# Pre-split product operands through DRAM, shared PSUM accumulation in the row products, earlier row loads and a reordered final product in the hybrid block kernel

A Trainium2 kernel in Tile, reviewed for correctness before it was run.

## The reference

~~~python
import jax, jax.numpy as jnp
from jax import lax
import numpy as np
D_MODEL = 1024
BATCH = 1
SEQ = 2048
DEPTH = 1
CONV_WIDTH = 3
CONV_DIM = D_MODEL
CONV_GROUPS = 8
SGU_DIM = D_MODEL
SGU_HEADS = 8
SGU_HEAD_DIM = SGU_DIM // SGU_HEADS
CHUNK = 128
N_BRANCHES = 2
D_FF = 4 * D_MODEL
IN_COLS = 3 * CONV_DIM + 2 * SGU_DIM + N_BRANCHES * D_MODEL
EPS = 1e-6
kernel_name = "hybrid_shortconv_chunked_sgu_block"
SPLIT_POINTS = [
    CONV_DIM,
    2 * CONV_DIM,
    3 * CONV_DIM,
    3 * CONV_DIM + SGU_DIM,
    3 * CONV_DIM + 2 * SGU_DIM,
    3 * CONV_DIM + 2 * SGU_DIM + D_MODEL,
]
def rms_norm(x, g):
    xf = x.astype(jnp.float32)
    y = xf * lax.rsqrt(jnp.mean(xf * xf, axis=-1, keepdims=True) + EPS)
    return (y * g.astype(jnp.float32)).astype(x.dtype)
def layer_norm(x, g, b):
    xf = x.astype(jnp.float32)
    mu = jnp.mean(xf, axis=-1, keepdims=True)
    xc = xf - mu
    var = jnp.mean(xc * xc, axis=-1, keepdims=True)
    y = xc * lax.rsqrt(var + EPS) * g.astype(jnp.float32) + b.astype(jnp.float32)
    return y.astype(x.dtype)
def causal_depthwise_conv(z, w):
    seq = z.shape[1]
    zp = jnp.pad(z, ((0, 0), (CONV_WIDTH - 1, 0), (0, 0)))
    y = w[0] * zp[:, 0:seq]
    for k in range(1, CONV_WIDTH):
        y = y + w[k] * zp[:, k:k + seq]
    return y
def chunked_spatial_gating(u, v, w_s, b_s, ln_g, ln_b):
    bsz, seq, _ = v.shape
    n_chunks = seq // CHUNK
    vn = layer_norm(v, ln_g, ln_b).reshape(bsz, n_chunks, CHUNK, SGU_HEADS, SGU_HEAD_DIM)
    causal_mask = jnp.tril(jnp.ones((CHUNK, CHUNK), dtype=w_s.dtype))
    mixed = jnp.einsum('hts,bnshd->bnthd', w_s * causal_mask, vn)
    mixed = mixed + jnp.transpose(b_s)[None, None, :, :, None]
    return u * mixed.reshape(bsz, seq, SGU_DIM)
def setup_inputs(seed: int = 0) -> dict:
    key = jax.random.key(seed)
    ks = jax.random.split(key, 14)
    f32 = jnp.float32
    x = jax.random.normal(ks[0], (BATCH, SEQ, D_MODEL), f32)
    norm_mix = 1.0 + 0.02 * jax.random.normal(ks[1], (DEPTH, D_MODEL), f32)
    w_in = jax.random.normal(ks[2], (DEPTH, D_MODEL, IN_COLS), f32) * D_MODEL ** -0.5
    conv_w = jax.random.normal(ks[3], (DEPTH, CONV_WIDTH, CONV_DIM), f32) * CONV_WIDTH ** -0.5
    sgu_w = jax.random.normal(ks[4], (DEPTH, SGU_HEADS, CHUNK, CHUNK), f32) * CHUNK ** -0.5
    sgu_b = 1.0 + 0.02 * jax.random.normal(ks[5], (DEPTH, SGU_HEADS, CHUNK), f32)
    sgu_ln_g = 1.0 + 0.02 * jax.random.normal(ks[6], (DEPTH, SGU_DIM), f32)
    sgu_ln_b = 0.02 * jax.random.normal(ks[7], (DEPTH, SGU_DIM), f32)
    w_out = jax.random.normal(ks[8], (DEPTH, D_MODEL, D_MODEL), f32) * D_MODEL ** -0.5
    norm_mlp = 1.0 + 0.02 * jax.random.normal(ks[9], (DEPTH, D_MODEL), f32)
    w_ff1 = jax.random.normal(ks[10], (DEPTH, D_MODEL, D_FF), f32) * D_MODEL ** -0.5
    w_ff2 = jax.random.normal(ks[11], (DEPTH, D_FF, D_MODEL), f32) * D_FF ** -0.5
    final_norm = 1.0 + 0.02 * jax.random.normal(ks[12], (D_MODEL,), f32)
    return {
        "x": x, "norm_mix": norm_mix, "w_in": w_in, "conv_w": conv_w,
        "sgu_w": sgu_w, "sgu_b": sgu_b, "sgu_ln_g": sgu_ln_g, "sgu_ln_b": sgu_ln_b,
        "w_out": w_out, "norm_mlp": norm_mlp, "w_ff1": w_ff1, "w_ff2": w_ff2,
        "final_norm": final_norm,
    }
def reference(x, norm_mix, w_in, conv_w, sgu_w, sgu_b, sgu_ln_g, sgu_ln_b,
              w_out, norm_mlp, w_ff1, w_ff2, final_norm):
    for l in range(DEPTH):
        h = rms_norm(x, norm_mix[l])
        proj = jnp.einsum('bsd,dc->bsc', h, w_in[l])
        c_gate, b_gate, a_in, u, v, g_a, g_b = jnp.split(proj, SPLIT_POINTS, axis=-1)
        y_a = b_gate * causal_depthwise_conv(c_gate * a_in, conv_w[l])
        y_b = chunked_spatial_gating(jax.nn.gelu(u), jax.nn.gelu(v), sgu_w[l], sgu_b[l],
                                     sgu_ln_g[l], sgu_ln_b[l])
        merged = jax.nn.sigmoid(g_a) * y_a + jax.nn.sigmoid(g_b) * y_b
        x = x + jnp.einsum('bsd,de->bse', merged, w_out[l])
        h = rms_norm(x, norm_mlp[l])
        hid = jnp.square(jax.nn.relu(jnp.einsum('bsd,df->bsf', h, w_ff1[l])))
        x = x + jnp.einsum('bsf,fd->bsd', hid, w_ff2[l])
    return rms_norm(x, final_norm)
_first_inputs = setup_inputs
def setup_inputs(seed=0):
    import zlib
    import numpy as np
    out = dict(_first_inputs(seed))
    spreads = {}
    factors = {'norm_mix': 2.697,
     'sgu_b': 35.988,
     'sgu_ln_g': 52.123,
     'sgu_ln_b': 54.375,
     'norm_mlp': 12.8,
     'final_norm': 8.237}
    for name, (base, spread) in spreads.items():
        noise = np.random.default_rng([zlib.crc32(name.encode()), seed]).standard_normal(out[name].shape)
        drawn = base * np.exp(spread * noise) if base else spread * noise
        out[name] = __import__('jax').numpy.asarray(drawn.astype(out[name].dtype))
    for name, factor in factors.items():
        out[name] = (out[name] * factor).astype(out[name].dtype)
    return out
_narrow_inputs = setup_inputs
def setup_inputs(seed=0):
    out = dict(_narrow_inputs(seed))
    wider = {'sgu_b': 3.86, 'sgu_ln_g': 4.08, 'sgu_ln_b': 4.08, 'final_norm': 3.21}
    for name, times in wider.items():
        mean = out[name].mean()
        out[name] = (mean + times * (out[name] - mean)).astype(out[name].dtype)
    return out
_drawn_inputs = setup_inputs
def setup_inputs(seed=0):
    import zlib
    import numpy as np
    out = dict(_drawn_inputs(seed))
    spreads = {}
    factors = {}
    for name, (base, spread) in spreads.items():
        noise = np.random.default_rng([zlib.crc32(name.encode()), seed]).standard_normal(out[name].shape)
        drawn = base * np.exp(spread * noise) if base else spread * noise
        out[name] = __import__('jax').numpy.asarray(drawn.astype(out[name].dtype))
    for name, factor in factors.items():
        out[name] = (out[name] * factor).astype(out[name].dtype)
    return out
~~~

## The kernel before

This version passed the check below.

~~~python
from contextlib import ExitStack
import concourse.bass as bass
import concourse.tile as tile
from concourse import mybir
from concourse.masks import make_identity
from concourse._compat import with_exitstack
F32 = mybir.dt.float32
F32R = mybir.dt.float32r
BF16 = mybir.dt.bfloat16
AF = mybir.ActivationFunctionType
ALU = mybir.AluOpType
P = 128
D = 1024
KT = D // P
EPS = 1e-6
HB = 512
BLK = 2 * HB
CH = HB // P
WARM = 20
NF = 32
NPAIR = NF // 2
ORDER = "1674253"
GROUP = {"1": "b", "6": "b", "7": "b", "4": "b", "2": "d", "5": "c", "3": "c"}
ROW_ORDER = "1265734"
QUARTER = {"2": (0, 0), "3": (0, 1), "4": (1, 0), "5": (1, 1)}
ROW_QUARTERS = {
    "1": ((0, 0),), "2": ((0, 0),), "6": ((0, 1),), "5": ((1, 1), (0, 1)),
    "7": ((1, 1),), "3": ((0, 1),), "4": ((1, 0),),
}
C_SEG, B_SEG, A_SEG, U_SEG, V_SEG, GA_SEG, GB_SEG = range(7)
G_MIX, G_MLP, G_CONV, G_LN = 0, 1, 2, 5
@with_exitstack
def hybrid_block_kernel(
    ctx: ExitStack,
    tc: tile.TileContext,
    x: bass.AP,
    norm_mix: bass.AP,
    w_in: bass.AP,
    conv_w: bass.AP,
    sgu_w: bass.AP,
    sgu_b: bass.AP,
    sgu_ln_g: bass.AP,
    sgu_ln_b: bass.AP,
    w_out: bass.AP,
    norm_mlp: bass.AP,
    w_ff1: bass.AP,
    w_ff2: bass.AP,
    final_norm: bass.AP,
    out: bass.AP,
):
    nc = tc.nc
    x, out = x[0], out[0]
    w_in, w_out, w_ff1, w_ff2 = w_in[0], w_out[0], w_ff1[0], w_ff2[0]
    S = x.shape[0]
    NBLK = S // BLK
    H = sgu_w.shape[1]
    lo, hi = slice(0, HB), slice(HB, D)
    def pool(name, bufs, **kw):
        return ctx.enter_context(tc.tile_pool(name=name, bufs=bufs, reuse_waits="tile", **kw))
    const = pool("const", 1)
    stat = pool("stat", 12)
    psum = ctx.enter_context(tc.tile_pool(name="psum", bufs=8, space=bass.MemoryType.PSUM))
    hold = pool("hold", 1)
    wunit = pool("wunit", 4)
    rawq = pool("rawq", 9)
    half = pool("half", 8)
    big = pool("big", 12)
    count = [0]
    def nm(s):
        count[0] += 1
        return f"{s}_{count[0]}"
    def slot(dt=F32):
        return big.tile([P, D], dt, tag="big", name=nm("big"))
    def hf(dt=F32):
        return half.tile([P, HB], dt, tag="hf", name=nm("hf"))
    def rq():
        return rawq.tile([P, HB], F32, tag="rq", name=nm("rq"))
    def wtile():
        return wunit.tile([P, 2, HB], F32R, tag="wu", name=nm("wu"))
    def bank():
        return psum.tile([P, HB], F32, tag="ps", name=nm("ps"))
    def small(n):
        return stat.tile([P, n], F32, tag=f"st{n}", name=nm("st"))
    def held(place, dt=F32R):
        shape = [P, 2, CH, HB] if dt == F32R else [P, CH, D]
        return hold.tile(shape, dt, tag=f"hold{place}", name=nm("hold"))
    def add(o, a, b):
        nc.vector.tensor_tensor(o, a, b, ALU.add)
    def sub(o, a, b):
        nc.vector.tensor_tensor(o, a, b, ALU.subtract)
    def mul(o, a, b):
        nc.vector.tensor_tensor(o, a, b, ALU.mult)
    def copy(o, a):
        nc.scalar.activation(o, a, AF.Copy)
    def split(h, l, src):
        copy(h, src)
        sub(l, src, h.bitcast(F32))
    def split_new(src):
        u = wtile()
        split(u[:, 0, :], u[:, 1, :], src)
        return u
    def passes(ps, stat_of, mov_of, first, last, goes_on=False):
        for n, (a, b) in enumerate(((0, 0), (0, 1), (1, 0))):
            nc.tensor.matmul(
                ps,
                lhsT=stat_of(a),
                rhs=mov_of(b),
                start=first and n == 0,
                stop=last and n == 2,
                skip_group_check=goes_on,
            )
    ident = const.tile([P, P], F32, name="ident")
    make_identity(nc, ident)
    mhalf = const.tile([P, 1], F32, name="mhalf")
    nc.gpsimd.memset(mhalf, -0.5)
    junk = const.tile([P, D], BF16, name="junk")
    vecs = const.tile([P, 6 * KT], F32, name="vecs")
    zt = const.tile([P, 2, 2 + BLK], F32, name="zt")
    tails = const.tile([P, KT, 2], F32, name="tails")
    def dram(name, shape):
        return tc.dram_tile(shape, F32, name=name)
    blocks = range(NBLK)
    x1d = [[dram(f"x1d{b}_{i}", [P, D]) for i in range(2 * CH)] for b in blocks]
    h1d = [{p: dram(f"h1d{b}_{p}", [P, CH, HB]) for p in ORDER + "x"} for b in blocks]
    h2d = [{p: dram(f"h2d{b}_{p}", [P, CH, HB]) for p in ORDER} for b in blocks]
    mixd = [[dram(f"mixd{b}_{h}", [P, BLK]) for h in range(H)] for b in blocks]
    md = [{p: dram(f"md{b}_{p}", [P, CH, HB]) for p in ORDER} for b in blocks]
    hidd = [{p: dram(f"hidd{b}_{p}", [P, NPAIR, HB]) for p in ORDER} for b in blocks]
    sgd = [dram(f"sgd{i}", [P, D]) for i in range(3)]
    def vec(row, k):
        return vecs[:, row * KT + k : row * KT + k + 1]
    def load_vecs():
        rows = const.tile([6 * KT, P], F32, name="vec_rows")
        for n, v in ((G_MIX, norm_mix[0]), (G_MLP, norm_mlp[0]), (G_LN, sgu_ln_g[0])):
            nc.sync.dma_start(
                out=rows[n * KT : (n + 1) * KT, :], in_=v.rearrange("(k p) -> k p", p=P)
            )
        nc.sync.dma_start(
            out=rows[G_CONV * KT : (G_CONV + 3) * KT, :],
            in_=conv_w[0].rearrange("w (k p) -> (w k) p", p=P),
        )
        ps = bank()
        nc.tensor.transpose(ps[:, : 6 * KT], rows, ident[: 6 * KT, : 6 * KT])
        nc.vector.tensor_copy(vecs, ps[:, : 6 * KT])
    def rstd_of(ssq):
        v = small(1)
        nc.vector.tensor_scalar(v, ssq, 1.0 / D, EPS, ALU.mult, ALU.add)
        r = small(1)
        nc.gpsimd.tensor_tensor(r, v, mhalf, ALU.pow)
        return r
    def rms_row(t):
        ssq = small(1)
        nc.scalar.activation(junk, t, AF.Square, accum_out=ssq)
        nc.vector.tensor_scalar(t, t, rstd_of(ssq), None, ALU.mult)
    def quarter_jobs(row_of, g_row, dst, first_too=False):
        st = {}
        def begin(i):
            t = slot()
            nc.sync.dma_start(out=t, in_=row_of(i))
            rms_row(t)
            st[i] = t
        def turned(i):
            t, a = st.pop(i), slot()
            for k0 in (0, CH):
                ps = bank()
                for k in range(CH):
                    nc.tensor.transpose(
                        ps[:, k * P : (k + 1) * P], t[:, (k0 + k) * P : (k0 + k + 1) * P], ident
                    )
                g = vecs[:, g_row * KT + k0 : g_row * KT + k0 + CH]
                nc.vector.tensor_tensor(
                    a[:, k0 * P : (k0 + CH) * P].rearrange("p (k t) -> p k t", k=CH),
                    ps.rearrange("p (k t) -> p k t", k=CH),
                    g.unsqueeze(2).to_broadcast([P, CH, P]),
                    ALU.mult,
                )
            st["a", i] = a
        def sums(r):
            a1, a2 = st.pop(("a", r)), st.pop(("a", r + CH))
            a11, a12, a21, a22 = a1[:, lo], a1[:, hi], a2[:, lo], a2[:, hi]
            def sink(p, a):
                nc.gpsimd.dma_start(out=dst[p][:, r, :], in_=a)
            sink("1", a11)
            s1, s2, s3, s4 = hf(), hf(), hf(), hf()
            add(s1, a21, a22)
            sub(s2, s1, a11)
            sink("6", s2)
            sub(s3, a11, a21)
            sink("7", s3)
            sink("4", a22)
            sink("2", a12)
            sink("5", s1)
            sub(s4, a12, s2)
            sink("3", s4)
            if first_too:
                sink("x", a21)
        return begin, turned, sums
    def quarters(hq, src, p, place=None):
        parts = []
        def load():
            for q in range(2):
                t = slot()
                r = src[p][:, 2 * q : 2 * q + 2, :]
                nc.sync.dma_start(out=t.rearrange("p (r c) -> p r c", r=2), in_=r)
                parts.append(t)
        def prep():
            t = held(place or p)
            for q, part in enumerate(parts):
                a, b = [
                    t[:, e, :, 2 * q * P : 2 * (q + 1) * P].rearrange("p k (r t) -> p r k t", r=2)
                    for e in range(2)
                ]
                split(a, b, part.rearrange("p (r k t) -> p r k t", r=2, k=CH))
            hq[p] = t
        return load, prep
    def step(load, prep, run):
        return {"load": load, "prep": prep, "run": run, "before": []}
    def nothing():
        pass
    def bring(s, load, prep):
        f, g = s["load"], s["prep"]
        s["load"] = lambda: (load(), f())
        s["prep"] = lambda: (prep(), g())
    def drive(steps, loads_ahead, prep_ahead):
        nl, npre = 0, 0
        for s, st in enumerate(steps):
            while nl < min(len(steps), s + loads_ahead + 1):
                steps[nl]["load"]()
                nl += 1
            while npre < min(len(steps), s + prep_ahead + 1):
                steps[npre]["prep"]()
                npre += 1
            for f in st["before"]:
                f()
            st["run"]()
    def weight_sums(p, raw, st, keep):
        b11, b12, b21, b22 = raw
        if p == "6":
            sub(b11, b12, b11)
            sub(b12, b22, b12)
        if p == "6" or (p == "4" and not keep):
            t = hf()
            sub(t, b22, b11)
            st["t2"] = t
        if p == "4":
            sub(st["t2"], b21, st["t2"])
        return {
            "1": b11, "6": st.get("t2"), "7": b12, "4": st.get("t2"),
            "2": b21, "5": b11, "3": b22,
        }[p]
    def pair_steps(hq, cols, sink):
        raw, units, st = [], {}, {}
        def load():
            for n in range(2):
                for k in range(2):
                    t = rq()
                    src = cols[n][k * HB : (k + 1) * HB, :]
                    nc.sync.dma_start(
                        out=t.rearrange("p (k c) -> p k c", k=CH),
                        in_=src.rearrange("(k p) c -> p k c", p=P),
                    )
                    raw.append(t)
        def prep(p):
            b11, b21, b12, b22 = raw
            units[p] = split_new(weight_sums(p, (b11, b12, b21, b22), st, True))
        def run(p):
            first = p in "125"
            if first:
                st[GROUP[p]] = bank()
            ps = st[GROUP[p]]
            u, h = units.pop(p), hq[p]
            for k in range(CH):
                passes(
                    ps,
                    lambda a: u[:, a, k * P : (k + 1) * P],
                    lambda b: h[:, b, k, :],
                    first and k == 0,
                    k == CH - 1,
                    not first,
                )
            if p in "167":
                st["s" + p] = hf()
                copy(st["s" + p], ps)
            else:
                m, n = QUARTER[p]
                sink(m, n, ps, {"2": st["s1"], "3": st["s6"], "5": st["s7"], "4": None}[p])
        return {
            p: step(load if p == "1" else nothing, lambda p=p: prep(p), lambda p=p: run(p))
            for p in ORDER
        }
    def stagger(pairs):
        place = {}
        for i, pr in enumerate(pairs):
            for n, p in enumerate(ORDER):
                place[7 * i + 2 * n + 1] = pr[p]
        return [place[k] for k in sorted(place)]
    def plus(t, ps, addend):
        if addend is None:
            return ps
        add(t, ps, addend)
        return t
    sg = {}
    def load_sgu():
        wt = slot()
        w3 = wt.rearrange("p (h s) -> p h s", h=H)
        nc.sync.dma_start(out=w3, in_=sgu_w[0].rearrange("h t s -> t h s"))
        mask = rq()[:, :P]
        nc.gpsimd.memset(mask, 1.0)
        nc.gpsimd.affine_select(
            out=mask,
            in_=mask,
            pattern=[[-1, P]],
            compare_op=ALU.is_ge,
            fill=0.0,
            base=0,
            channel_multiplier=1,
        )
        for h in range(H):
            mul(w3[:, h, :], w3[:, h, :], mask)
        sg["w3"] = w3
    def turn_sgu():
        w3 = sg.pop("w3")
        sg["w"] = []
        for q in range(H // 4):
            t = slot(F32R)
            t4 = t.rearrange("p (h a t) -> p h a t", h=4, a=2)
            ps = bank()
            for i in range(4):
                nc.tensor.transpose(ps[:, i * P : (i + 1) * P], w3[:, 4 * q + i, :], ident)
            ps3 = ps.rearrange("p (h t) -> p h t", h=4)
            copy(t4[:, :, 0, :], ps3)
            sub(t4[:, :, 1, :], ps3, t4[:, :, 0, :].bitcast(F32))
            nc.gpsimd.dma_start(out=sgd[q], in_=t.bitcast(F32))
            sg["w"].append(t)
    def sgu_product(h, parts):
        ps = bank()
        for c in range(2):
            o = ps[:, c * 2 * P : (c + 1) * 2 * P]
            r = sg["w"][(h + c) // 4][:, (h + c) % 4 * 2 * P : ((h + c) % 4 + 1) * 2 * P]
            for n, part in enumerate(parts):
                nc.tensor.matmul(o, lhsT=part(h + c), rhs=r, start=n == 0, stop=n == 1)
        return ps.rearrange("p (c a t) -> p c a t", c=2, a=2)
    def sgu_bias():
        lnb, t = slot(), slot()
        nc.sync.dma_start(out=lnb, in_=sgu_ln_b[0].partition_broadcast(P))
        nc.sync.dma_start(out=t, in_=sgu_b[0].rearrange("h t -> (h t)").partition_broadcast(P))
        bh, bl = slot(F32R), slot(F32R)
        split(bh, bl, lnb)
        parts = [lambda g, v=v: v[:, g * P : (g + 1) * P] for v in (bh, bl)]
        for h in range(0, H, 2):
            p4 = sgu_product(h, parts)
            th = t[:, h * P : (h + 2) * P].rearrange("p (c t) -> p c t", c=2)
            add(th, p4[:, :, 0, :], th)
            add(th, p4[:, :, 1, :], th)
        nc.gpsimd.dma_start(out=sgd[2], in_=t)
        sg["bias"] = t
    def reload_sgu():
        sg["w"] = []
        for q in range(2):
            t = slot(F32R)
            nc.sync.dma_start(out=t.bitcast(F32), in_=sgd[q])
            sg["w"].append(t)
        sg["bias"] = slot()
        nc.sync.dma_start(out=sg["bias"], in_=sgd[2])
    def ln_jobs(blk, m, gv, sums):
        st = {}
        def norm(i):
            t = gv[i]
            mu, nmu, ssq = small(1), small(1), small(1)
            add(mu, sums[:, 2 * i : 2 * i + 1], sums[:, 2 * i + 1 : 2 * i + 2])
            nc.vector.tensor_scalar(nmu, mu, -1.0 / D, None, ALU.mult)
            nc.vector.tensor_scalar(t, t, nmu, None, ALU.add)
            nc.scalar.activation(junk, t, AF.Square, accum_out=ssq)
            nc.vector.tensor_scalar(t, t, rstd_of(ssq), None, ALU.mult)
            vh, vl = slot(F32R), slot(F32R)
            split(vh, vl, t)
            gv[i] = None
            st[i] = (vh, vl)
        def mix(i, q):
            vh, vl = st[i]
            t = hf()
            t3 = t.rearrange("p (h t) -> p h t", h=4)
            for c in (0, 2):
                h = 4 * q + c
                parts = [lambda g, v=v: v[:, g * P : (g + 1) * P] for v in (vh, vl)]
                p4 = sgu_product(h, parts)
                for e in range(2):
                    g, o = vec(G_LN, h + e), t3[:, c + e, :]
                    b = sg["bias"][:, (h + e) * P : (h + e + 1) * P]
                    nc.vector.scalar_tensor_tensor(o, p4[:, e, 1, :], g, b, ALU.mult, ALU.add)
                    nc.vector.scalar_tensor_tensor(o, p4[:, e, 0, :], g, o, ALU.mult, ALU.add)
                    c0 = m * HB + i * P
                    nc.gpsimd.dma_start(out=mixd[blk][h + e][:, c0 : c0 + P], in_=o)
            if q == 1:
                st.pop(i)
        return norm, mix
    def v_steps(blk, hq, done):
        steps = []
        for m in range(2):
            st = {}
            for h in range(2):
                for k in range(KT):
                    def load(k=k, h=h, r=[]):
                        t = rq()
                        c0 = V_SEG * D + h * HB
                        nc.sync.dma_start(out=t, in_=w_in[k * P : (k + 1) * P, c0 : c0 + HB])
                        return t
                    box = {}
                    def prep(box=box):
                        box["u"] = split_new(box.pop("raw"))
                    def run(m=m, h=h, k=k, box=box, st=st):
                        if h == 0 and k == 0:
                            st["gv"], st["sums"] = [None] * CH, small(2 * CH)
                        if k == 0:
                            st["banks"] = [bank() for _ in range(CH)]
                        u = box.pop("u")
                        a_of = hq[("12", "x4")[m][k // CH]]
                        for i in range(CH):
                            passes(
                                st["banks"][i],
                                lambda a: a_of[:, a, k % CH, i * P : (i + 1) * P],
                                lambda b: u[:, b, :],
                                k == 0,
                                k == KT - 1,
                            )
                        if k < KT - 1:
                            return
                        for i in range(CH):
                            if h == 0:
                                st["gv"][i] = slot()
                            nc.scalar.activation(
                                st["gv"][i][:, h * HB : (h + 1) * HB],
                                st["banks"][i],
                                AF.Gelu_apprx_tanh,
                                accum_out=st["sums"][:, 2 * i + h : 2 * i + h + 1],
                            )
                        if h == 1:
                            done(m, st["gv"], st["sums"])
                    steps.append(
                        step(lambda f=load, box=box: box.update(raw=f()), prep, run)
                    )
        return steps
    def in_steps(blk, hq):
        pairs = []
        for j in range(CH):
            st = {}
            def tok(m):
                return slice(m * HB, (m + 1) * HB)
            def ztok(m):
                return slice(2 + m * HB, 2 + (m + 1) * HB)
            def start(j=j, st=st):
                st["cs"] = [slot() for _ in range(2)]
                for n in range(2):
                    if blk == 0:
                        nc.gpsimd.memset(zt[:, n, 0:2], 0.0)
                    else:
                        nc.gpsimd.tensor_copy(zt[:, n, 0:2], tails[:, j + CH * n, :])
            def c_sink(m, n, ps, a, st=st):
                o = st["cs"][n][:, tok(m)]
                if a is None:
                    copy(o, ps)
                else:
                    add(o, ps, a)
            def a_sink(m, n, ps, a, j=j, st=st):
                z, c = zt[:, n, ztok(m)], st["cs"][n][:, tok(m)]
                mul(z, plus(z, ps, a), c)
                if (m, n) == QUARTER[ORDER[-1]]:
                    st.pop("cs")
                    st["y"] = [slot() for _ in range(2)]
                    for e in range(2):
                        y, k = st["y"][e], j + CH * e
                        nc.scalar.activation(
                            y, zt[:, e, 0:BLK], AF.Copy, scale=vec(G_CONV, k)
                        )
                        for w in (1, 2):
                            nc.vector.scalar_tensor_tensor(
                                y, zt[:, e, w : w + BLK], vec(G_CONV + w, k), y, ALU.mult, ALU.add
                            )
                        if blk + 1 < NBLK:
                            nc.gpsimd.tensor_copy(tails[:, k, :], zt[:, e, BLK : BLK + 2])
            def b_sink(m, n, ps, a, st=st):
                y = st["y"][n][:, tok(m)]
                mul(y, y, plus(hf() if a is not None else None, ps, a))
            def gate(act, name, last, m, n, ps, a, j=j, st=st):
                if name == "gate" and name not in st:
                    st[name] = [slot() for _ in range(2)]
                    st["fresh"] = 4
                o = st[name][n][:, tok(m)]
                if name == "gate" and st["fresh"]:
                    st["fresh"] -= 1
                    nc.scalar.activation(o, plus(o, ps, a), act)
                    return
                t = hf()
                nc.scalar.activation(t, plus(t, ps, a), act)
                mul(o, o, t)
                if last and (m, n) == QUARTER[ORDER[-1]]:
                    finish(j, st)
            def load_mix(j=j, st=st):
                st["mix"] = [slot() for _ in range(2)]
                for n in range(2):
                    nc.gpsimd.dma_start(out=st["mix"][n], in_=mixd[blk][j + CH * n])
            def finish(j, st):
                y1, y2 = st.pop("y")
                for g, m, y in zip(st.pop("gate"), st["mix"], (y1, y2)):
                    mul(g, g, m)
                    add(y, y, g)
                m1, m2 = st.pop("mix")
                a11, a21, a12, a22 = y1[:, lo], y1[:, hi], y2[:, lo], y2[:, hi]
                s1, s2, s3, s4 = m1[:, lo], m1[:, hi], m2[:, lo], m2[:, hi]
                add(s1, a21, a22)
                sub(s3, a11, a21)
                sub(s2, s1, a11)
                sub(s4, a12, s2)
                for p, src in zip(ORDER, (a11, s2, s3, a22, a12, s1, s4)):
                    nc.gpsimd.dma_start(out=md[blk][p][:, j, :], in_=src)
            def u_gate(*a, last, j=j, st=st, gate=gate):
                gate(AF.Gelu_apprx_tanh, "gate", last, *a)
            def ga_gate(*a, last, gate=gate):
                gate(AF.Sigmoid, "y", last, *a)
            def gb_gate(*a, last, gate=gate):
                gate(AF.Sigmoid, "gate", last, *a)
            def with_last(f, last):
                return lambda m, n, ps, a: f(m, n, ps, a, last=last)
            if j % 2 == 0:
                order = [
                    (C_SEG, c_sink), (A_SEG, a_sink), (U_SEG, with_last(u_gate, False)),
                    (B_SEG, b_sink), (GA_SEG, with_last(ga_gate, False)),
                    (GB_SEG, with_last(gb_gate, True)),
                ]
            else:
                order = [
                    (C_SEG, c_sink), (A_SEG, a_sink), (GB_SEG, with_last(gb_gate, False)),
                    (B_SEG, b_sink), (GA_SEG, with_last(ga_gate, False)),
                    (U_SEG, with_last(u_gate, True)),
                ]
            for n, (seg, sink) in enumerate(order):
                cols = [
                    w_in[:, seg * D + (j + CH * e) * P : seg * D + (j + CH * e + 1) * P]
                    for e in range(2)
                ]
                pr = pair_steps(hq, cols, sink)
                if n == 0:
                    pr["4"]["before"].append(start)
                if n == 4:
                    pr["7"]["before"].append(load_mix)
                pairs.append(pr)
        return stagger(pairs)
    def row_steps(a_src, w, rows_of, nk, i0, x1, places, finish):
        wrows, hid, banks, units, hraw = ({}, {}), {}, {}, {}, {}
        np_ = (nk + CH - 1) // CH
        def load(p, n):
            if p in "12":
                e = "12".index(p)
                if n % CH == 0:
                    wrows[e][n // CH] = held(places[e][n // CH], F32)
                r0 = rows_of(i0 + n)[e]
                nc.sync.dma_start(out=wrows[e][n // CH][:, n % CH, :], in_=w[r0 : r0 + P, :])
            t = rq()
            nc.sync.dma_start(out=t, in_=a_src[p][:, i0 + n, :])
            hraw[p, n] = t
        def prep(p, n):
            if n % CH == 0:
                hid[p, n // CH] = held(places[2]())
            h = hid[p, n // CH]
            split(h[:, 0, n % CH, :], h[:, 1, n % CH, :], hraw.pop((p, n)))
            w1 = wrows[0][n // CH][:, n % CH, :]
            raw = (w1[:, lo], w1[:, hi], None, None)
            if p != "1":
                w2 = wrows[1][n // CH][:, n % CH, :]
                raw = raw[:2] + (w2[:, lo], w2[:, hi])
            units[p, n] = split_new(weight_sums(p, raw, {}, False))
        def run(p, n):
            first = p in "1253"
            if n == 0:
                banks[p] = [bank() for _ in range(CH)] if first else banks["1"]
            u = units.pop((p, n))
            h = hid[p, n // CH]
            for r in range(CH):
                passes(
                    banks[p][r],
                    lambda a: h[:, a, n % CH, r * P : (r + 1) * P],
                    lambda b: u[:, b, :],
                    first and n == 0,
                    n == nk - 1,
                    not first,
                )
            if n < nk - 1:
                return
            for r in range(CH):
                for m, c in ROW_QUARTERS[p]:
                    t = x1[r + m * CH][:, c * HB : (c + 1) * HB]
                    add(t, banks[p][r], t)
                    if p in "2734":
                        finish(r + m * CH, c)
        return [
            step(
                lambda p=p, n=n: load(p, n),
                lambda p=p, n=n: prep(p, n),
                lambda p=p, n=n: run(p, n),
            )
            for p in ROW_ORDER
            for n in range(nk)
        ]
    def rows_in(x1, src, m, place=None):
        t = None if place is None else held(place, F32)
        for i in range(CH):
            x1[m * CH + i] = slot() if t is None else t[:, i, :]
            nc.sync.dma_start(out=x1[m * CH + i], in_=src(m * CH + i))
    def rotate(names):
        k = [0]
        def nxt():
            k[0] += 1
            return names[(k[0] - 1) % len(names)]
        return nxt
    def out_steps(blk, w_at, nxt, rows_at):
        x1, halves = [None] * (2 * CH), set()
        def finish(i, h):
            if (i, 1 - h) in halves:
                nc.gpsimd.dma_start(out=x1d[blk][i], in_=x1[i])
                x1[i] = None
            halves.add((i, h))
        steps = row_steps(
            md[blk], w_out, lambda i: (i * P, (i + CH) * P), CH, 0, x1, (w_at[0], w_at[1], nxt), finish
        )
        r0 = blk * BLK
        for m in range(2):
            steps[(1, 6)[m]]["before"].append(
                lambda m=m: rows_in(
                    x1, lambda i: x[r0 + i * P : r0 + (i + 1) * P, :], m, rows_at[m]
                )
            )
        return steps
    def ff1_steps(blk, hq):
        def one(i):
            st = {}
            def sink(m, n, ps, a):
                if not st:
                    st["m"] = [slot(), slot()]
                t = st["m"][n][:, m * HB : (m + 1) * HB]
                nc.scalar.activation(t, plus(t, ps, a), AF.Relu)
                nc.scalar.activation(t, t, AF.Square)
                if (m, n) != QUARTER[ORDER[-1]]:
                    return
                m1, m2 = st["m"]
                a11, a21, a12, a22 = m1[:, lo], m1[:, hi], m2[:, lo], m2[:, hi]
                s12, s34 = slot(), slot()
                s1, s2, s3, s4 = s12[:, lo], s12[:, hi], s34[:, lo], s34[:, hi]
                add(s1, a21, a22)
                sub(s3, a11, a21)
                sub(s2, s1, a11)
                sub(s4, a12, s2)
                for p, src in zip(ORDER, (a11, s2, s3, a22, a12, s1, s4)):
                    nc.gpsimd.dma_start(out=hidd[blk][p][:, i, :], in_=src)
            return sink
        return stagger(
            [
                pair_steps(
                    hq, [w_ff1[:, (2 * i + n) * P : (2 * i + n + 1) * P] for n in range(2)], one(i)
                )
                for i in range(NPAIR)
            ]
        )
    def ff2_steps(blk, nxt):
        x1, fs = [None] * (2 * CH), {}
        sums = {}
        def finish(i, h):
            if not sums:
                sums["t"] = small(2 * CH)
                sums["fin"] = slot()
                nc.sync.dma_start(out=sums["fin"], in_=final_norm.partition_broadcast(P))
            fin = sums["fin"]
            t = x1[i]
            th = t[:, h * HB : (h + 1) * HB]
            ssq = small(1)
            nc.scalar.activation(junk[:, :HB], th, AF.Square, accum_out=ssq)
            mul_fin = lambda: mul(th, th, fin[:, h * HB : (h + 1) * HB])
            if i not in fs:
                fs[i] = sums["t"][:, i : i + 1]
                nc.vector.tensor_scalar(fs[i], ssq, 1.0 / D, EPS, ALU.mult, ALU.add)
                mul_fin()
                return
            v, r = small(1), small(1)
            nc.vector.scalar_tensor_tensor(v, ssq, 1.0 / D, fs[i], ALU.mult, ALU.add)
            nc.gpsimd.tensor_tensor(r, v, mhalf, ALU.pow)
            mul_fin()
            r0 = blk * BLK + i * P
            nc.scalar.activation(t[:, lo], t[:, lo], AF.Copy, scale=r)
            nc.scalar.dma_start(out=out[r0 : r0 + P, lo], in_=t[:, lo])
            nc.vector.tensor_scalar(t[:, hi], t[:, hi], r, None, ALU.mult)
            nc.scalar.dma_start(out=out[r0 : r0 + P, hi], in_=t[:, hi])
        steps = []
        for chunk in range(2):
            nk = NPAIR // 2
            steps += row_steps(
                hidd[blk],
                w_ff2,
                lambda i: (2 * i * P, (2 * i + 1) * P),
                nk,
                chunk * nk,
                x1,
                ("14", "25", nxt),
                finish if chunk == 1 else lambda i, h: None,
            )
        for m in range(2):
            steps[(4, 12)[m]]["before"].append(
                lambda m=m: rows_in(x1, lambda i: x1d[blk][i], m)
            )
        return steps
    wz = wtile()
    nc.vector.memset(wz.bitcast(F32), 0.0)
    ps = bank()
    for _ in range(WARM):
        nc.tensor.matmul(ps, lhsT=wz[:, 0, :P], rhs=wz[:, 0, :], start=True, stop=True)
    hqs = [{} for _ in blocks]
    h0, first = hqs[0], {}
    def first_rows(m):
        t = held("67"[m], F32)
        for i in range(CH):
            r0 = m * HB + i * P
            nc.sync.dma_start(out=t[:, i, :], in_=x[r0 : r0 + P, :])
        first["rows", m] = t
    def first_norm(m):
        for i in range(CH):
            rms_row(first["rows", m][:, i, :])
    def first_turn(m, k):
        t = first["rows", m]
        p = ("12", "x4")[m][k // CH]
        if k % CH == 0:
            h0[p] = held("3" if p == "x" else p)
        ps = bank()
        for i in range(CH):
            nc.tensor.transpose(ps[:, i * P : (i + 1) * P], t[:, i, k * P : (k + 1) * P], ident)
        g = vec(G_MIX, k)
        hh, hl = h0[p][:, 0, k % CH, :], h0[p][:, 1, k % CH, :]
        nc.scalar.activation(hh, ps, AF.Copy, scale=g)
        nc.vector.scalar_tensor_tensor(hl, ps, g, hh.bitcast(F32), ALU.mult, ALU.subtract)
        if m == 0:
            a = hf()
        else:
            if k % 2 == 0:
                first["pair"] = slot()
            a = first["pair"][:, (k % 2) * HB : (k % 2 + 1) * HB]
        nc.scalar.activation(a, ps, AF.Copy, scale=g)
        first[p, k % CH] = a
    def first_sums(k):
        a11, a12, a21, a22 = [first.pop((p, k)) for p in "12x4"]
        add(a22, a21, a22)
        sub(a21, a11, a21)
        sub(a11, a22, a11)
        sub(a12, a12, a11)
        first["4", k] = a12
        for p, a in (("6", a11), ("7", a21), ("5", a22)):
            if k == 0:
                h0[p] = held(p)
            split(h0[p][:, 0, k, :], h0[p][:, 1, k, :], a)
    def first_last():
        h0["3"] = held("3")
        for k in range(CH):
            split(h0["3"][:, 0, k, :], h0["3"][:, 1, k, :], first.pop(("4", k)))
    first_rows(0)
    load_vecs()
    late = {}
    def done(blk):
        def f(m, gv, sums):
            late[blk, m] = ln_jobs(blk, m, gv, sums)
        return f
    def at(steps, n, f):
        steps[n]["before"].append(f)
    def at_jobs(steps, n0, every, lag, jobs):
        begin, turned, sums = jobs
        for n in range(2 * CH):
            i = n // 2 + CH * (n % 2)
            s = n0 + int(n * every)
            at(steps, s, lambda i=i: begin(i))
            at(steps, s + lag, lambda i=i: turned(i))
            if n % 2:
                at(steps, s + lag + 1, lambda r=n // 2: sums(r))
    def at_mixes(steps, n0, every, lag, jobs_of):
        for i in range(CH):
            at(steps, n0 + i * every, lambda i=i: jobs_of()[0](i))
            for q in range(2):
                at(steps, n0 + i * every + lag + q, lambda i=i, q=q: jobs_of()[1](i, q))
    phases = []
    def weave(steps):
        if phases:
            tail, head = phases[-4:], steps[:4]
            phases[-4:] = [f for ab in zip(tail, head) for f in ab]
            phases.extend(steps[4:])
        else:
            phases.extend(steps)
    for blk in blocks:
        hq = hqs[blk]
        v, inn = v_steps(blk, hq, done(blk)), in_steps(blk, hq)
        if blk == 0:
            for k in range(2, KT):
                at(v, k - 1, lambda k=k: first_turn(0, k))
            at(v, 1, lambda: first_rows(1))
            at(v, 2, lambda: load_sgu())
            at(v, 6, lambda: first_norm(1))
            at(v, 7, turn_sgu)
            at(v, 9, sgu_bias)
            for k in range(KT):
                at(v, 10 + k // 2, lambda k=k: first_turn(1, k))
            for k in range(CH):
                at(v, 15 + 3 * k, lambda k=k: first_sums(k))
            at(inn, 4, first_last)
        else:
            at(v, 0, reload_sgu)
            for n, (p, place) in enumerate((("1", None), ("2", None), ("x", "3"), ("4", None))):
                bring(v[n * 4 + (n > 1) * 8], *quarters(hq, h1d[blk], p, place))
            for n, p in enumerate("675"):
                bring(v[19 + 3 * n], *quarters(hq, h1d[blk], p))
            bring(inn[5], *quarters(hq, h1d[blk], "3"))
        at_mixes(v, 17, 3, 4, lambda blk=blk: late[blk, 0])
        at_mixes(inn, 4, 2, 4, lambda blk=blk: late[blk, 1])
        if blk + 1 < NBLK:
            r0 = (blk + 1) * BLK
            jobs = quarter_jobs(
                lambda i, r0=r0: x[r0 + i * P : r0 + (i + 1) * P, :], G_MIX, h1d[blk + 1], True
            )
            at_jobs(inn, 44, 11, 8, jobs)
        weave(v)
        weave(inn)
    def h2_jobs(blk):
        return quarter_jobs(lambda i: x1d[blk][i], G_MLP, h2d[blk])
    hqs = [{} for _ in blocks]
    nxt_g = rotate("673")
    outs = [
        out_steps(0, "16", rotate("7425"), (None, None)),
        out_steps(1, "74", rotate("3162162"), ("5", "3")),
    ]
    ff1s = [ff1_steps(blk, hqs[blk]) for blk in blocks]
    for blk in blocks:
        for n, p in enumerate(ORDER):
            load, prep = quarters(hqs[blk], h2d[blk], p)
            s = ff1s[blk][(0, 1, 2, 3, 4, 6, 8)[n]]
            if blk == 0:
                at(outs[1], min(27, 20 + n), load)
                bring(s, nothing, prep)
            elif n < 2:
                at(ff1s[0], 7 * NPAIR - 10 + n, load)
                bring(s, nothing, prep)
            else:
                bring(s, load, prep)
    begin, turned, sums = h2_jobs(0)
    for n, s in enumerate((8, 9, 10, 11, 16, 17, 18, 19)):
        i = n // 2 + CH * (n % 2)
        at(outs[1], (2, 3, 5, 6, 10, 11, 12, 13)[n], lambda i=i: begin(i))
        at(outs[1], s, lambda i=i: turned(i))
        if n % 2:
            at(outs[1], s, lambda r=n // 2: sums(r))
    at_jobs(ff1s[0], 16, 10, 6, h2_jobs(1))
    for ph in outs + ff1s + [ff2_steps(blk, nxt_g) for blk in blocks]:
        weave(ph)
    first_norm(0)
    for k in range(2):
        first_turn(0, k)
    drive(phases, 8, 3)
_INS = [
    "x", "norm_mix", "w_in", "conv_w", "sgu_w", "sgu_b", "sgu_ln_g", "sgu_ln_b",
    "w_out", "norm_mlp", "w_ff1", "w_ff2", "final_norm",
]
def kernel(**inputs):
    import numpy as _np
    import concourse.bacc as _bacc
    import concourse.tile as _tile
    from concourse.bass_utils import run_bass_kernel_spmd as _run
    nc = _bacc.Bacc(
        "TRN2", target_bir_lowering=False, num_devices=1, dynamic_dma_scratch_size=1024
    )
    arrays, args = {}, []
    for name in _INS:
        a = _np.ascontiguousarray(inputs[name])
        arrays[f"in_{name}_dram"] = a
        args.append(
            nc.dram_tensor(
                f"in_{name}_dram", a.shape, mybir.dt.from_np(a.dtype), kind="ExternalInput"
            ).ap()
        )
    shape = tuple(inputs["x"].shape)
    args.append(nc.dram_tensor("out_dram", shape, F32, kind="ExternalOutput").ap())
    with _tile.TileContext(nc) as tc:
        with tc.manual_schedule(engines={mybir.EngineType.PE, mybir.EngineType.SP}):
            hybrid_block_kernel(tc, *args)
    r = _run(nc, [arrays], core_ids=[0])
    return r.results[0]["out_dram"]
~~~

## The change

The output projection now reads merged-activation operands already divided into their two fp32r parts. `finish` splits them, `md` stores both parts, and the SP queue loads them straight into the held tiles, which takes the splits out of the projection phase. Where no other PE work needs PSUM, product 3 accumulates on product 5's banks, so one vector add per row tile disappears. Row loads for the norm jobs are issued some steps before the norm. The very last product finishes one row tile at a time, so the final norm and stores overlap the remaining matmuls.

~~~diff
--- before.py
+++ after.py
@@ -123,9 +123,9 @@
     x1d = [[dram(f"x1d{b}_{i}", [P, D]) for i in range(2 * CH)] for b in blocks]
     h1d = [{p: dram(f"h1d{b}_{p}", [P, CH, HB]) for p in ORDER + "x"} for b in blocks]
     h2d = [{p: dram(f"h2d{b}_{p}", [P, CH, HB]) for p in ORDER} for b in blocks]
     mixd = [[dram(f"mixd{b}_{h}", [P, BLK]) for h in range(H)] for b in blocks]
-    md = [{p: dram(f"md{b}_{p}", [P, CH, HB]) for p in ORDER} for b in blocks]
+    md = [{p: dram(f"md{b}_{p}", [P, 2, CH, HB]) for p in ORDER} for b in blocks]
     hidd = [{p: dram(f"hidd{b}_{p}", [P, NPAIR, HB]) for p in ORDER} for b in blocks]
     sgd = [dram(f"sgd{i}", [P, D]) for i in range(3)]
     def vec(row, k):
         return vecs[:, row * KT + k : row * KT + k + 1]
@@ -153,13 +153,13 @@
         nc.scalar.activation(junk, t, AF.Square, accum_out=ssq)
         nc.vector.tensor_scalar(t, t, rstd_of(ssq), None, ALU.mult)
     def quarter_jobs(row_of, g_row, dst, first_too=False):
         st = {}
+        def load(i):
+            st[i] = slot()
+            nc.sync.dma_start(out=st[i], in_=row_of(i))
         def begin(i):
-            t = slot()
-            nc.sync.dma_start(out=t, in_=row_of(i))
-            rms_row(t)
-            st[i] = t
+            rms_row(st[i])
         def turned(i):
             t, a = st.pop(i), slot()
             for k0 in (0, CH):
                 ps = bank()
@@ -193,9 +193,9 @@
             sub(s4, a12, s2)
             sink("3", s4)
             if first_too:
                 sink("x", a21)
-        return begin, turned, sums
+        return load, begin, turned, sums
     def quarters(hq, src, p, place=None):
         parts = []
         def load():
             for q in range(2):
@@ -511,9 +511,11 @@
                 sub(s3, a11, a21)
                 sub(s2, s1, a11)
                 sub(s4, a12, s2)
                 for p, src in zip(ORDER, (a11, s2, s3, a22, a12, s1, s4)):
-                    nc.gpsimd.dma_start(out=md[blk][p][:, j, :], in_=src)
+                    t = slot(F32R).rearrange("p (a c) -> p a c", a=2)
+                    split(t[:, 0, :], t[:, 1, :], src)
+                    nc.gpsimd.dma_start(out=md[blk][p][:, :, j, :], in_=t.bitcast(F32))
             def u_gate(*a, last, j=j, st=st, gate=gate):
                 gate(AF.Gelu_apprx_tanh, "gate", last, *a)
             def ga_gate(*a, last, gate=gate):
                 gate(AF.Sigmoid, "y", last, *a)
@@ -544,9 +546,11 @@
                 if n == 4:
                     pr["7"]["before"].append(load_mix)
                 pairs.append(pr)
         return stagger(pairs)
-    def row_steps(a_src, w, rows_of, nk, i0, x1, places, finish):
+    def row_steps(
+        a_src, w, rows_of, nk, i0, x1, places, finish, is_split=False, free=False, late=False
+    ):
         wrows, hid, banks, units, hraw = ({}, {}), {}, {}, {}, {}
         np_ = (nk + CH - 1) // CH
         def load(p, n):
             if p in "12":
@@ -554,45 +558,62 @@
                 if n % CH == 0:
                     wrows[e][n // CH] = held(places[e][n // CH], F32)
                 r0 = rows_of(i0 + n)[e]
                 nc.sync.dma_start(out=wrows[e][n // CH][:, n % CH, :], in_=w[r0 : r0 + P, :])
+            if is_split:
+                if n == 0:
+                    hid[p, 0] = held(places[2]())
+                nc.sync.dma_start(out=hid[p, 0].bitcast(F32)[:, :, n, :], in_=a_src[p][:, :, n, :])
+                return
             t = rq()
             nc.sync.dma_start(out=t, in_=a_src[p][:, i0 + n, :])
             hraw[p, n] = t
         def prep(p, n):
-            if n % CH == 0:
-                hid[p, n // CH] = held(places[2]())
-            h = hid[p, n // CH]
-            split(h[:, 0, n % CH, :], h[:, 1, n % CH, :], hraw.pop((p, n)))
+            if not is_split:
+                if n % CH == 0:
+                    hid[p, n // CH] = held(places[2]())
+                h = hid[p, n // CH]
+                split(h[:, 0, n % CH, :], h[:, 1, n % CH, :], hraw.pop((p, n)))
             w1 = wrows[0][n // CH][:, n % CH, :]
             raw = (w1[:, lo], w1[:, hi], None, None)
             if p != "1":
                 w2 = wrows[1][n // CH][:, n % CH, :]
                 raw = raw[:2] + (w2[:, lo], w2[:, hi])
             units[p, n] = split_new(weight_sums(p, raw, {}, False))
         def run(p, n):
-            first = p in "1253"
+            first = p in ("1253" if free else "125")
             if n == 0:
-                banks[p] = [bank() for _ in range(CH)] if first else banks["1"]
-            u = units.pop((p, n))
-            h = hid[p, n // CH]
-            for r in range(CH):
+                banks[p] = [bank() for _ in range(CH)] if first else banks["3" if p in "53" else "1"]
+                if p == "5":
+                    banks["3"] = banks[p]
+            def tile(r, n):
+                u, h = units[p, n], hid[p, n // CH]
                 passes(
                     banks[p][r],
                     lambda a: h[:, a, n % CH, r * P : (r + 1) * P],
                     lambda b: u[:, b, :],
                     first and n == 0,
                     n == nk - 1,
                     not first,
                 )
-            if n < nk - 1:
-                return
-            for r in range(CH):
-                for m, c in ROW_QUARTERS[p]:
+            def read(r):
+                for m, c in ROW_QUARTERS[p] if free or p != "5" else ((1, 1),):
                     t = x1[r + m * CH][:, c * HB : (c + 1) * HB]
                     add(t, banks[p][r], t)
                     if p in "2734":
                         finish(r + m * CH, c)
+            if late and p == "4" and n >= nk - CH:
+                r = n - (nk - CH)
+                for k in range(nk - CH, nk):
+                    tile(r, k)
+                read(r)
+                return
+            for r in range(CH):
+                tile(r, n)
+            units.pop((p, n))
+            if n == nk - 1:
+                for r in range(CH):
+                    read(r)
         return [
             step(
                 lambda p=p, n=n: load(p, n),
                 lambda p=p, n=n: prep(p, n),
@@ -611,17 +632,26 @@
         def nxt():
             k[0] += 1
             return names[(k[0] - 1) % len(names)]
         return nxt
-    def out_steps(blk, w_at, nxt, rows_at):
+    def out_steps(blk, w_at, nxt, rows_at, free):
         x1, halves = [None] * (2 * CH), set()
         def finish(i, h):
             if (i, 1 - h) in halves:
                 nc.gpsimd.dma_start(out=x1d[blk][i], in_=x1[i])
                 x1[i] = None
             halves.add((i, h))
         steps = row_steps(
-            md[blk], w_out, lambda i: (i * P, (i + CH) * P), CH, 0, x1, (w_at[0], w_at[1], nxt), finish
+            md[blk],
+            w_out,
+            lambda i: (i * P, (i + CH) * P),
+            CH,
+            0,
+            x1,
+            (w_at[0], w_at[1], nxt),
+            finish,
+            is_split=True,
+            free=free,
         )
         r0 = blk * BLK
         for m in range(2):
             steps[(1, 6)[m]]["before"].append(
@@ -699,8 +729,9 @@
                 chunk * nk,
                 x1,
                 ("14", "25", nxt),
                 finish if chunk == 1 else lambda i, h: None,
+                late=chunk == 1 and blk + 1 == NBLK,
             )
         for m in range(2):
             steps[(4, 12)[m]]["before"].append(
                 lambda m=m: rows_in(x1, lambda i: x1d[blk][i], m)
@@ -766,12 +797,13 @@
         return f
     def at(steps, n, f):
         steps[n]["before"].append(f)
     def at_jobs(steps, n0, every, lag, jobs):
-        begin, turned, sums = jobs
+        load, begin, turned, sums = jobs
         for n in range(2 * CH):
             i = n // 2 + CH * (n % 2)
             s = n0 + int(n * every)
+            at(steps, s - 4, lambda i=i: load(i))
             at(steps, s, lambda i=i: begin(i))
             at(steps, s + lag, lambda i=i: turned(i))
             if n % 2:
                 at(steps, s + lag + 1, lambda r=n // 2: sums(r))
@@ -825,10 +857,10 @@
         return quarter_jobs(lambda i: x1d[blk][i], G_MLP, h2d[blk])
     hqs = [{} for _ in blocks]
     nxt_g = rotate("673")
     outs = [
-        out_steps(0, "16", rotate("7425"), (None, None)),
-        out_steps(1, "74", rotate("3162162"), ("5", "3")),
+        out_steps(0, "16", rotate("7425"), (None, None), False),
+        out_steps(1, "74", rotate("3162162"), ("5", "3"), True),
     ]
     ff1s = [ff1_steps(blk, hqs[blk]) for blk in blocks]
     for blk in blocks:
         for n, p in enumerate(ORDER):
@@ -841,12 +873,13 @@
                 at(ff1s[0], 7 * NPAIR - 10 + n, load)
                 bring(s, nothing, prep)
             else:
                 bring(s, load, prep)
-    begin, turned, sums = h2_jobs(0)
-    for n, s in enumerate((8, 9, 10, 11, 16, 17, 18, 19)):
+    load, begin, turned, sums = h2_jobs(0)
+    for n, s in enumerate((9, 9, 10, 11, 17, 17, 18, 19)):
         i = n // 2 + CH * (n % 2)
-        at(outs[1], (2, 3, 5, 6, 10, 11, 12, 13)[n], lambda i=i: begin(i))
+        at(outs[1], (2, 4, 4, 5, 8, 9, 10, 10)[n], lambda i=i: load(i))
+        at(outs[1], (4, 6, 6, 7, 12, 12, 13, 13)[n], lambda i=i: begin(i))
         at(outs[1], s, lambda i=i: turned(i))
         if n % 2:
             at(outs[1], s, lambda r=n // 2: sums(r))
     at_jobs(ff1s[0], 16, 10, 6, h2_jobs(1))
~~~

## The check

The check is the build for the chip, then a run in the instruction-level simulator with its race detector on. The run must end, and the outputs must be finite and agree with the reference within bounds. The ways it can end:

A. it passes
B. a data race: two accesses to the same memory (SBUF, PSUM or DRAM) that nothing orders, a PSUM bank conflict among them
C. a semaphore race: a wait that different increments can meet, or an increment or clear that is not ordered with a wait and can change what the wait sees
D. deadlock or hang: instructions wait on each other for ever, whether the build finds the cycle, the simulator stops, or the run times out
E. NaN or inf turns up in an output or on the way
F. wrong values: finite, but they differ from the reference by more than the check allows
G. a read of memory that was never written or still holds another tile's data, or an access out of bounds
H. the build refuses the kernel: no space, an operand or instruction that the hardware rules do not allow, or a check of the builder such as low-precision accumulation
I. the chip stops the program with an error

## The review, before the run

**PSUM banks (8).** With `free=False`, `first` is `p in "125"`, and `banks["3"] = banks[p]` keeps product 5's four banks for product 3. Product 1's four stay in use through product 4, so all eight are taken from product 5's first step to product 3's last. Any `bank()` in that window would stop the in-order PE.
- `outs[0]`: the window is steps 12–23. Weaving touches only steps 0–3 and 24–27, and the only hooks are `rows_in`.
- ff2: the hooks are `rows_in` at steps 4 and 12. Weaving touches only product 1 at the head and product 4 at the tail.
- `outs[1]` has transposes at 9–11 and 17–19. It gets `free=True`, so product 5's banks are released after their reads.

**Algebra.** With `free=False`, product 5 is added only to (1,1). Product 3's bank then holds P5+P3 and goes to (0,1). Product 3 runs with `start=False` and `skip_group_check`, as products 6, 7 and 4 already do on product 1's banks. The sums match the old ones.

**Held places (one slot each).** The `is_split` load now takes the place eight steps ahead on in-order SP, rather than in `prep`. The doubtful cases, with X and Y the positions of step 0 of `outs[0]` and `outs[1]`:
- `outs[0]` product 1 takes "7" at X-8, before in-step 157. The old "7" is last read at in-step 162. SP stalls, but steps 157–162 need no later SP load (the last pair's weights load before step 150) and no new SP tile comes between.
- `outs[0]` product 2 takes "4" just before in-step 164, its last reader. Nothing that step needs is behind it on SP.
- `outs[1]` product 2 takes "1" at Y-1, while `outs[0]`'s weight rows there are still needed by the prep of its step 27 (at Y+2). That prep needs the `wunit` slot of position Y+1. PE through Y+1 uses only loads already issued.
- The remaining `is_split` loads take their places after the last use in code order: 7,4,2,5,7,4,2, then 3,1,6,2,1,6,2.

**Big slots (12).** `finish` adds seven temporaries, each needing only ACT, DVE and its DMA.
- Block 1, j=3: y, gate and mix take 6 and the early x rows 4, leaving 2.
- Block 0, with quarter jobs: 6, plus at most 2 row tiles and 2 turned tiles, still leaves 2.
- At the block seam: 6 plus 3 SGU tiles, with the quarter parts already prepared.

The temporaries cycle in what remains.

**Order through DRAM.** `load(0)` in `outs[1]` is at step 2. `x1d[0][0]` is complete at `outs[0]` step 23. `load(4)` is at step 4, after `outs[0]` step 27 has written that row. `md[1]` is written by in-step 167, well before `outs[1]` loads it.

**Late product.** At n=4 the run uses units 4–7. `drive(phases, 8, 3)` has prepared through s+3, exactly n=7, and this last phase's tail is not woven. Four `wunit` slots hold four units, with no later prep. Accumulation order and `stop` per bank are correct, and `read(r)` touches a bank PE has finished.

**Shapes and dtypes.** Source and destination are `[P, 2, HB]`, both F32 after the bitcast. A DMA into a bitcast F32R tile feeding matmul already exists in `reload_sgu`. The bits survive the round trip, so the numerics hold.

**Closures.** `lambda i=i: load(i)` binds late to the kernel-scope `load`, which is not reassigned after `h2_jobs(0)`. The earlier quarter loads were passed by value.

**Descriptors.** Each `md` store has 256 runs instead of 128 on the GpSimd queue, with `dynamic_dma_scratch_size=1024`. By the Trainium skill's "DMA: Bandwidth & Descriptors", a descriptor is 16 bytes and a full-width transfer spreads over 16 engines. That makes about 17 per engine against perhaps 64 ring entries. The 64 is an estimate, but it leaves room.

Least trust: the eight-bank window with `free=False`, together with SP waiting on held places that later PE steps still read. Both close by the step counts above.

A 0.83, B 0.02, C 0.01, D 0.06, E 0.01, F 0.02, G 0.02, H 0.03, I 0.00

Forecast: A

## The result

The version passed the check. It also gave the right result on a Trainium2 chip.

## An earlier try

An earlier version of this change produced NaN or inf:

~~~text
NonfiniteError: x1d0_4_98 has 131072 nan elements, 100%
~~~

From that version to this one:

~~~diff
--- before.py
+++ after.py
@@ -877,8 +877,8 @@
     load, begin, turned, sums = h2_jobs(0)
     for n, s in enumerate((9, 9, 10, 11, 17, 17, 18, 19)):
         i = n // 2 + CH * (n % 2)
-        at(outs[1], (1, 2, 2, 3, 8, 9, 10, 10)[n], lambda i=i: load(i))
-        at(outs[1], (4, 5, 5, 6, 12, 12, 13, 13)[n], lambda i=i: begin(i))
+        at(outs[1], (2, 4, 4, 5, 8, 9, 10, 10)[n], lambda i=i: load(i))
+        at(outs[1], (4, 6, 6, 7, 12, 12, 13, 13)[n], lambda i=i: begin(i))
         at(outs[1], s, lambda i=i: turned(i))
         if n % 2:
             at(outs[1], s, lambda r=n // 2: sums(r))
~~~

## Which parts matter

Each of these was run through the same check:

- the change without its part at lines 558 to 578 (from `t = rq()`) of the kernel before: was refused by the build ("AssertionError: in_.size() = 262144, out.size() = 65536 in_.shape = (128, 4, 512), out.shape = (128, 512) /   line 884, in hybrid_block_kernel: drive(phases, 8, 3) /   line 228, in drive: steps[nl]["load"]()")

## Why

**Row loads against the woven tail of `outs[0]`.** The earlier try decides this one. `weave` interleaves the last four steps of one phase with the first four of the next. The code order there is `outs[0]` 24, `outs[1]` 0, `outs[0]` 25, `outs[1]` 1, `outs[0]` 26, `outs[1]` 2, `outs[0]` 27, `outs[1]` 3, `outs[1]` 4. `drive` calls a step's `before` hooks just ahead of its `run`.

`ROW_ORDER = "1265734"` with four steps per product puts product 3 at steps 20–23 and product 4 at 24–27. `finish` stores `x1d[blk][i]` only when both halves are done. Rows 0–3 are therefore written at step 23, and rows 4–7 at step 27.

With `i = n // 2 + CH * (n % 2)`, n=1 is row 4. The earlier try put `load(4)` at `outs[1]` step 2, one position ahead of `outs[0]` step 27. Tile takes dependencies from code order, so this read came before the only write of that row and did not wait for it. The message names `x1d0_4`, wholly NaN: 131072 is 128 × 1024.

Rows 0, 1 and 5 were already late enough at steps 1, 2 and 3. The passing version uses `(2, 4, 4, 5, 8, 9, 10, 10)`, so row 4 loads at step 4. Step 3 is the first legal place by this count, and the kernel before, which passed, issued row 4's load there inside `begin`. The same edit also moved some `begin` hooks. No run separates the two, but `begin` only reads what `load` brought in.

**Store and load of `md`.** The tile grew to `[P, 2, CH, HB]`. `finish` writes `[:, :, j, :]` and the `is_split` branch reads `a_src[p][:, :, n, :]`. Without the load-side part, the old `a_src[p][:, i0 + n, :]` selects a `(128, 4, 512)` view for a `(128, 512)` tile, and the build refuses it. Here a half-applied layout change is caught by shape alone.

**PSUM with `free=False`.** Product 5 keeps its four banks through product 3, and product 1 keeps four through product 4. All eight are held over `outs[0]` steps 12–23, where no hook calls `bank()`. `outs[1]` has transposes at 17–19 and gets `free=True`, so product 5's banks are released before product 3 takes new ones. Passing `False` there would leave those transposes, on the in-order PE, waiting for banks that product 3 releases later in code order (not run). The sums hold because product 5 is read only into (1,1), and P5+P3 goes to (0,1).

**Held places.** The load of `outs[0]` product 2 takes "4" just before in-step 164 in code order, and in-step 164 still reads the old tile. The waiter (SP) thus stands earlier in code than the holder's last read (PE). SP waits for PE. PE does not wait back, because the last pair's weight loads were issued before in-step 150. A load needed by in-step 164 but queued behind that one would have closed a cycle (not run).

**Late product.** At n=4 the run needs units 4–7. `drive(phases, 8, 3)` has prepared exactly through n=7, and `wunit` has four slots. `late` is set only for the final chunk, whose tail is not woven. A prep distance of 2 would leave unit 7 missing from `units` (not run).

The evidence does not isolate bank sharing, the held places, the big slots or the late product. For these there is only the overall pass and the counts.

## On a chip

The result states that this version also gave the right values on a Trainium2 chip, so correctness there is not left open for the inputs used. The simulator exposed the premature row read because it fills unwritten memory with NaN; what a chip would have read from that DRAM tile is not shown. Whether the reordering saves time is also not shown.

## The review in hindsight

The forecast was right. The deciding step was "`load(4)` is at step 4, after `outs[0]` step 27 has written that row", which is exactly the order that the earlier try broke by loading row 4 at step 2. The review also checked `load(0)` against step 23 and found the `free=True` reason for `outs[1]`.

It left gaps. The review gave its least trust to the eight-bank window and the held places, and passed over the row hooks in a few lines. It did not write out the woven order, so it did not show that step 3 is the boundary and that only one step of margin remains.

The 64 ring entries in its descriptor paragraph were an estimate, admitted as such: 1024 divided by 16 bytes, while neither the code nor a page says that the scratch is counted that way for a ring. That concern was closed by the pass rather than by the count. The claim that the seven temporaries of `finish` cycle through the remaining big slots was also counted only in outline.

## What to carry to other kernels

When a load is hoisted earlier in a schedule that interleaves two phases, write out the merged order and place the load after the step that stores the data. A dependency tracker that follows code order gives a read no wait on a write that comes later in the code; here that showed up as an intermediate tile full of NaN. Check every index of a permuted list, because in the earlier try row 4 alone was early while its neighbours were safe. When a DRAM layout gains a dimension, change the store and the load together.
